# Start-up loads of the memory activations moved partly to the ACT queue, and longer waits in the RMS-statistic generators

A Trainium2 kernel in Tile, reviewed for correctness before it was run.

## The reference

~~~python
import math
import jax, jax.numpy as jnp
from jax import lax
import numpy as np
D_MODEL = 2048
BATCH = 1
SEQ = 256
DEPTH = 1
SWA_Q_HEADS = 16
SWA_KV_HEADS = 2
SWA_HEAD_DIM = 64
SWA_WINDOW = 128
GDN_HEADS = 4
GDN_HEAD_DIM = 128
GDN_CONV = 4
GDN_CHUNK = 64
N_MEM = 256
XA_HEADS = 4
XA_HEAD_DIM = 128
D_FF = 4 * D_MODEL
N_BRANCH = 3
RMS_EPS = 1e-6
L2_EPS = 1e-6
SWA_Q_W = SWA_Q_HEADS * SWA_HEAD_DIM
SWA_KV_W = SWA_KV_HEADS * SWA_HEAD_DIM
GDN_W = GDN_HEADS * GDN_HEAD_DIM
XA_W = XA_HEADS * XA_HEAD_DIM
IN_SPLITS = (SWA_Q_W, SWA_KV_W, SWA_KV_W, 3 * GDN_W, GDN_HEADS, GDN_HEADS, GDN_W, XA_W, N_BRANCH * D_MODEL)
IN_WIDTH = sum(IN_SPLITS)
kernel_name = 'hybrid_swa_sink_gdn_memxattn_relu2_block'
def rms_norm(x, g):
    xf = x.astype(jnp.float32)
    y = xf * lax.rsqrt(jnp.mean(xf * xf, axis=-1, keepdims=True) + RMS_EPS)
    return (y * g.astype(jnp.float32)).astype(x.dtype)
def l2_norm(x):
    return x * lax.rsqrt(jnp.sum(x * x, axis=-1, keepdims=True) + L2_EPS)
def split_cols(t, sizes):
    idx, acc = [], 0
    for s in sizes[:-1]:
        acc += s
        idx.append(acc)
    return jnp.split(t, idx, axis=-1)
def sliding_window_attention(q, k, v, sinks):
    B, S, HQ, hd = q.shape
    HKV = k.shape[2]
    G = HQ // HKV
    W = SWA_WINDOW
    nb = S // W
    qb = q.reshape(B, nb, W, HKV, G, hd)
    kb = k.reshape(B, nb, W, HKV, hd)
    vb = v.reshape(B, nb, W, HKV, hd)
    def with_prev(t):
        prev = jnp.pad(t, ((0, 0), (1, 0), (0, 0), (0, 0), (0, 0)))[:, :-1]
        return jnp.concatenate([prev, t], axis=2)
    kc, vc = with_prev(kb), with_prev(vb)
    s = jnp.einsum('bnqhgd,bnkhd->bnhgqk', qb, kc).astype(jnp.float32) * (hd ** -0.5)
    qi = jnp.arange(W)[:, None]
    kj = jnp.arange(2 * W)[None, :]
    band = (kj > qi) & (kj <= qi + W)
    not_pad = (jnp.arange(nb)[:, None, None] > 0) | (kj >= W)[None]
    mask = band[None] & not_pad
    s = jnp.where(mask[None, :, None, None], s, -jnp.inf)
    sk = sinks.astype(jnp.float32).reshape(HKV, G)[None, None, :, :, None, None]
    m = jnp.maximum(jnp.max(s, axis=-1, keepdims=True), sk)
    p = jnp.exp(s - m)
    denom = jnp.sum(p, axis=-1, keepdims=True) + jnp.exp(sk - m)
    pr = (p / denom).astype(v.dtype)
    o = jnp.einsum('bnhgqk,bnkhd->bnqhgd', pr, vc)
    return o.reshape(B, S, HQ * hd)
def causal_depthwise_conv(x, w):
    K, C = w.shape
    return lax.conv_general_dilated(
        x, w.reshape(K, 1, C), window_strides=(1,), padding=[(K - 1, 0)],
        dimension_numbers=('NWC', 'WIO', 'NWC'), feature_group_count=C)
def chunked_gated_delta_rule(q, k, v, g, beta):
    B, S, H, dk = q.shape
    dv = v.shape[-1]
    C = GDN_CHUNK
    N = S // C
    def to_chunks(t):
        return t.reshape(B, N, C, H, -1).transpose(1, 0, 3, 2, 4)
    qc, kc, vc = to_chunks(q), to_chunks(k), to_chunks(v)
    gc = g.reshape(B, N, C, H).transpose(1, 0, 3, 2)
    bc = beta.reshape(B, N, C, H).transpose(1, 0, 3, 2)
    gcum = jnp.cumsum(gc, axis=-1)
    causal = jnp.tril(jnp.ones((C, C), dtype=bool))
    strict = jnp.tril(jnp.ones((C, C), dtype=bool), k=-1)
    decay = jnp.exp(jnp.where(causal, gcum[..., :, None] - gcum[..., None, :], -jnp.inf))
    kk = jnp.einsum('nbhcd,nbhed->nbhce', kc, kc)
    lower = jnp.where(strict, bc[..., :, None] * kk * decay, 0.0)
    a_mat = jnp.eye(C, dtype=q.dtype) + lower
    rhs = jnp.concatenate([vc * bc[..., None], kc * (bc * jnp.exp(gcum))[..., None]], axis=-1)
    sol = lax.linalg.triangular_solve(a_mat, rhs, left_side=True, lower=True, unit_diagonal=True)
    u, w = sol[..., :dv], sol[..., dv:]
    qk = jnp.einsum('nbhcd,nbhed->nbhce', qc, kc) * decay
    q_dec = qc * jnp.exp(gcum)[..., None]
    k_dec = kc * jnp.exp(gcum[..., -1:] - gcum)[..., None]
    g_last = jnp.exp(gcum[..., -1])
    def step(state, inp):
        qk_i, qd_i, kd_i, u_i, w_i, gl_i = inp
        v_new = u_i - jnp.einsum('bhcd,bhde->bhce', w_i, state)
        o = jnp.einsum('bhcd,bhde->bhce', qd_i, state) + jnp.einsum('bhce,bhef->bhcf', qk_i, v_new)
        state = state * gl_i[..., None, None] + jnp.einsum('bhcd,bhce->bhde', kd_i, v_new)
        return state, o
    state0 = jnp.zeros((B, H, dk, dv), dtype=q.dtype)
    _, o = lax.scan(step, state0, (qk, q_dec, k_dec, u, w, g_last))
    return o.transpose(1, 0, 3, 2, 4).reshape(B, S, H, dv)
def gated_deltanet(qkv, a, b, z, conv_w, a_log, dt_bias, norm_w):
    B, S, _ = qkv.shape
    H, dh = GDN_HEADS, GDN_HEAD_DIM
    f32 = jnp.float32
    qkv = jax.nn.silu(causal_depthwise_conv(qkv, conv_w))
    q, k, v = jnp.split(qkv, 3, axis=-1)
    q = l2_norm(q.reshape(B, S, H, dh).astype(f32)) * (dh ** -0.5)
    k = l2_norm(k.reshape(B, S, H, dh).astype(f32))
    v = v.reshape(B, S, H, dh).astype(f32)
    beta = jax.nn.sigmoid(b.astype(f32))
    g = -jnp.exp(a_log.astype(f32)) * jax.nn.softplus(a.astype(f32) + dt_bias.astype(f32))
    o = chunked_gated_delta_rule(q, k, v, g, beta)
    o = rms_norm(o, norm_w) * jax.nn.silu(z.reshape(B, S, H, dh).astype(f32))
    return o.reshape(B, S, H * dh).astype(qkv.dtype)
def memory_cross_attention(q, mkv):
    B, S, _ = q.shape
    q = q.reshape(B, S, XA_HEADS, XA_HEAD_DIM)
    mk, mv = jnp.split(mkv, 2, axis=-1)
    mk = mk.reshape(B, N_MEM, XA_HEADS, XA_HEAD_DIM)
    mv = mv.reshape(B, N_MEM, XA_HEADS, XA_HEAD_DIM)
    s = jnp.einsum('bshd,bmhd->bhsm', q, mk).astype(jnp.float32) * (XA_HEAD_DIM ** -0.5)
    p = jax.nn.softmax(s, axis=-1).astype(mv.dtype)
    return jnp.einsum('bhsm,bmhd->bshd', p, mv).reshape(B, S, XA_W)
def setup_inputs(seed: int = 0) -> dict:
    key = jax.random.key(seed)
    ks = jax.random.split(key, 20)
    f32 = jnp.float32
    L, D = DEPTH, D_MODEL
    def nrm(k, shape, scale):
        return jax.random.normal(k, shape, f32) * scale
    x = nrm(ks[0], (BATCH, SEQ, D), 1.0)
    mem = nrm(ks[1], (BATCH, N_MEM, D), 1.0)
    g_mix = 1.0 + nrm(ks[2], (L, D), 0.02)
    w_in = nrm(ks[3], (L, D, IN_WIDTH), D ** -0.5)
    sinks = nrm(ks[4], (L, SWA_Q_HEADS), 0.5)
    conv_w = nrm(ks[5], (L, GDN_CONV, 3 * GDN_W), GDN_CONV ** -0.5)
    a_log = jnp.log(jax.random.uniform(ks[6], (L, GDN_HEADS), f32, 1.0, 16.0))
    dt = jnp.exp(jax.random.uniform(ks[7], (L, GDN_HEADS), f32, math.log(1e-3), math.log(1e-1)))
    dt_bias = dt + jnp.log(-jnp.expm1(-dt))
    gdn_norm_w = 1.0 + nrm(ks[8], (L, GDN_HEAD_DIM), 0.02)
    g_mem = 1.0 + nrm(ks[9], (L, D), 0.02)
    w_mem_kv = nrm(ks[10], (L, D, 2 * XA_W), D ** -0.5)
    w_swa_up = nrm(ks[11], (L, SWA_Q_W, D), SWA_Q_W ** -0.5)
    w_gdn_up = nrm(ks[12], (L, GDN_W, D), GDN_W ** -0.5)
    w_xa_up = nrm(ks[13], (L, XA_W, D), XA_W ** -0.5)
    w_out = nrm(ks[14], (L, D, D), D ** -0.5)
    g_mlp = 1.0 + nrm(ks[15], (L, D), 0.02)
    w_mlp_in = nrm(ks[16], (L, D, D_FF), D ** -0.5)
    w_mlp_out = nrm(ks[17], (L, D_FF, D), D_FF ** -0.5)
    g_final = 1.0 + nrm(ks[18], (D,), 0.02)
    return {'x': x, 'mem': mem, 'g_mix': g_mix, 'w_in': w_in, 'sinks': sinks, 'conv_w': conv_w,
            'a_log': a_log, 'dt_bias': dt_bias, 'gdn_norm_w': gdn_norm_w, 'g_mem': g_mem,
            'w_mem_kv': w_mem_kv, 'w_swa_up': w_swa_up, 'w_gdn_up': w_gdn_up, 'w_xa_up': w_xa_up,
            'w_out': w_out, 'g_mlp': g_mlp, 'w_mlp_in': w_mlp_in, 'w_mlp_out': w_mlp_out,
            'g_final': g_final}
def reference(x, mem, g_mix, w_in, sinks, conv_w, a_log, dt_bias, gdn_norm_w, g_mem, w_mem_kv,
              w_swa_up, w_gdn_up, w_xa_up, w_out, g_mlp, w_mlp_in, w_mlp_out, g_final):
    B, S, D = x.shape
    h = x
    for l in range(DEPTH):
        n = rms_norm(h, g_mix[l])
        p = n @ w_in[l]
        q_a, k_a, v_a, qkv_b, a_b, b_b, z_b, q_c, gate_logits = split_cols(p, IN_SPLITS)
        y_a = sliding_window_attention(
            q_a.reshape(B, S, SWA_Q_HEADS, SWA_HEAD_DIM),
            k_a.reshape(B, S, SWA_KV_HEADS, SWA_HEAD_DIM),
            v_a.reshape(B, S, SWA_KV_HEADS, SWA_HEAD_DIM), sinks[l])
        y_b = gated_deltanet(qkv_b, a_b, b_b, z_b, conv_w[l], a_log[l], dt_bias[l], gdn_norm_w[l])
        mkv = rms_norm(mem, g_mem[l]) @ w_mem_kv[l]
        y_c = memory_cross_attention(q_c, mkv)
        g_a, g_b, g_c = jnp.split(jax.nn.sigmoid(gate_logits), N_BRANCH, axis=-1)
        merged = g_a * (y_a @ w_swa_up[l]) + g_b * (y_b @ w_gdn_up[l]) + g_c * (y_c @ w_xa_up[l])
        h = h + merged @ w_out[l]
        u = rms_norm(h, g_mlp[l]) @ w_mlp_in[l]
        h = h + jnp.square(jax.nn.relu(u)) @ w_mlp_out[l]
    return rms_norm(h, g_final)
_drawn_inputs = setup_inputs
def setup_inputs(seed=0):
    import zlib
    import numpy as np
    out = dict(_drawn_inputs(seed))
    spreads = {}
    factors = {'g_mix': 4.746,
     'sinks': 200.0,
     'gdn_norm_w': 23.003,
     'g_mem': 36.314,
     'g_mlp': 13.191,
     'g_final': 22.861}
    for name, (base, spread) in spreads.items():
        noise = np.random.default_rng([zlib.crc32(name.encode()), seed]).standard_normal(out[name].shape)
        drawn = base * np.exp(spread * noise) if base else spread * noise
        out[name] = __import__('jax').numpy.asarray(drawn.astype(out[name].dtype))
    for name, factor in factors.items():
        out[name] = (out[name] * factor).astype(out[name].dtype)
    return out
~~~

## The kernel before

This version passed the check below.

Parts that the change does not touch are left out, as marked.

~~~python
from collections import defaultdict, deque
from contextlib import ExitStack
import numpy as np
import concourse.bass as bass
import concourse.tile as tile
from concourse import mybir
from concourse._compat import with_exitstack
F32 = mybir.dt.float32
F32R = mybir.dt.float32r
AF = mybir.ActivationFunctionType
ALU = mybir.AluOpType
AX = mybir.AxisListType
P = 128
T = 256
NT = 2
D = 2048
KD = D // P
CH = 64
EPS = 1e-6
PADS = 32, 52
CW = 1024
KC = CW // 512
WKV = KC * 264
WMAX = max(CW, WKV)
SHIFT, WBUF = 16, WMAX + 64
TAIL = 3
FIN = (0, slice(0, 256)), (1, slice(1536, 2048)), (0, slice(256, 1536))
RATE_A, RATE_B, RATE_C, RATE_S = 0.53, 0.5, 0.6, 0.83
OUT, WO = 8, 3
MT, HX = 4, 2
XSQ, XSC, MSQ = 5, (11, 12, 13, 14), 19
NEG = -1.0e30
RAW, SPL = 4, 4
AHEAD = 2
V_GMIX, V_GMEM, V_GMLP, V_CONV, V_NORM, V_SINK, V_ALOG, V_DTB, V_END = (
    0, 16, 32, 48, 96, 97, 113, 117, 121)
C_ID, C_PREV, C_CUR, C_CUM, C_BLK, C_DEC, C_DECN, C_BS, C_PLACE, C_LVL = range(10)
BS = 16
LEVELS = (16, 32)
C_END = C_LVL + len(LEVELS)
@with_exitstack
def tile_layer(ctx: ExitStack, tc: tile.TileContext, xT, memT, mem, wmk, wmv, wq, wkv, wqc, wqkv, wz, wg, wua, wub, wuc, wo, w1, w2, vec, cst, x, gfin, out):
    nc = tc.nc
    def pool(name, bufs, **kw):
        return ctx.enter_context(tc.tile_pool(name=name, bufs=bufs, **kw))
    def pad(n):
        if n:
            pool(f"pad{n}", 1).tile([P, n], F32, name=f"pad{n}")
    pad(PADS[0])
    big = pool("big", 1)
    keep = pool("keep", 1)
    pad(PADS[1])
    wraw = pool("wraw", RAW)
    wspl = pool("wspl", SPL)
    ev = pool("ev", 6)
    small = pool("small", 2)
    psm = pool("psm", 8, space=bass.MemoryType.PSUM)
    vc_ = keep.tile([P, V_END], F32, name="vec_sb")
    cs_ = keep.tile([P, C_END, P], F32, name="cst_sb")
# ... lines 60 to 62 left out
    ones_col = keep.tile([P, 1], F32, name="ones_col")
# ... lines 64 to 66 left out
    def mm_bank():
        return psm.tile([P, 512], F32, name="mm")
    def sm_bank():
        return psm.tile([P, 512], F32, name="mm")
    def chunks(w, s, n, c0=0):
        return [w[s, c0 + c] for c in range(n)]
    NK = KD // KC
    turned = set()
    def stationary(cs):
        turned.update(range(len(stream), len(stream) + len(cs)))
        return cs
    stream = []
    stream += stationary(chunks(wmk, 0, NK))
    stream += chunks(wmv, 0, NK)
    stream += stationary(chunks(wqc, 0, NK))
    stream += [wkv[c] for c in range(KD // KC)]
    for s in (1, 0, 2):
        stream += stationary(chunks(wqkv, s, NK))
    stream += stationary(chunks(wz, 0, NK) + chunks(wq, 0, NK) + chunks(wq, 1, NK))
    for gate, up, n in ((2, wuc, 4), (1, wub, 4), (0, wua, 8)):
        for s in range(4):
            stream += chunks(wg, 4 * gate + s, NK) + chunks(up, s, n // KC)
    for s in range(4):
        stream += chunks(wo, s, NK)
    for q in range(4):
        for s in range(4):
            stream += stationary(chunks(w1, 4 * q + s, NK))
        for s in range(4):
            stream += chunks(w2, s, NK, c0=NK * q)
    before_dma, before_split, after = defaultdict(list), defaultdict(list), defaultdict(list)
    raws, parts, done = {}, {}, [0, 0, 0]
    def issue_dma(i):
        src = stream[i]
        w = src.shape[-1]
        raws[i] = wraw.tile([P, WMAX], F32, name="raw")[:, :w]
        if i == 0:
            for f, c in zip(before_dma[i], pieces(i, w)):
                f()
                nc.sync.dma_start(out=raws[i][:, c], in_=src[:, c])
            return
        for f in before_dma[i]:
            f()
        nc.sync.dma_start(out=raws[i], in_=src)
    def pieces(i, w):
        n = KC if i == 0 else 1
        return [slice(w // n * k, w // n * (k + 1)) for k in range(n)]
    def issue_split(i):
        raw = raws.pop(i)
        w = raw.shape[-1]
        c0 = SHIFT if i in turned else 0
        hi = wspl.tile([P, WBUF], F32R, name="whi")[:, c0:c0 + w]
        lo = wspl.tile([P, WBUF], F32R, name="wlo")[:, c0:c0 + w]
        parts[i] = hi, lo
        fs = before_split[i]
        if i:
            for f in fs:
                f()
        for n, c in enumerate(pieces(i, w)):
            if i == 0:
                fs[n]()
            start(split(hi[:, c], lo[:, c], raw[:, c]))
    def weights(ncols):
        i = done[2]
        while done[0] < min(len(stream), i + AHEAD + RAW):
            issue_dma(done[0])
            done[0] += 1
        while done[1] < min(len(stream), i + AHEAD + 1):
# ... lines 134 to 138 left out
        return [t.rearrange("p (k c) -> p k c", c=ncols) for t in parts.pop(i)]
    def strip_w(k0, nk, acts, evac, nblk=4):
        banks = [mm_bank()[:, :T] for _ in range(nblk)]
        for k1 in range(k0, k0 + nk, KC):
            hi, lo = weights(512)
            last = k1 + KC == k0 + nk
            blocks = [(b, i) for b in range(nblk) for i in range(KC)]
            if done[2] == 1:
                blocks.sort(key=lambda t: t[1])
            for n, (b, i) in enumerate(blocks):
                cols = slice(b * P, (b + 1) * P)
                k = k1 + i
                nc.tensor.matmul(banks[b], lhsT=hi[:, i, cols], rhs=acts[:, k, 0], start=(k == k0), stop=False)
                nc.tensor.matmul(banks[b], lhsT=hi[:, i, cols], rhs=acts[:, k, 1], start=False, stop=False)
                nc.tensor.matmul(banks[b], lhsT=lo[:, i, cols], rhs=acts[:, k, 0], start=False,
                                 stop=(last and i == KC - 1))
                if n % KC < KC - 1:
                    continue
                if last:
                    start(evac(b, banks[b]))
                yield
    def mm_x(bank, acts, k, tt, hi, lo, first, last):
# ... lines 161 to 163 left out
        nc.tensor.matmul(bank, lhsT=acts[:, k, 1, tok], rhs=hi, start=False, stop=last)
    def strip_x(acts, evac, k0=0, nk=KD):
        banks = [mm_bank() for _ in range(NT)]
        for k1 in range(k0, k0 + nk, KC):
            hi, lo = weights(512)
            for tt in range(NT):
                for i in range(KC):
                    k = k1 + i
                    last = k == k0 + nk - 1
                    mm_x(banks[tt], acts, k, tt, hi[:, i], lo[:, i], k == k0, last)
                    if last:
                        start(evac(tt, banks[tt]))
                    yield
    def last_strip_x(acts, evac):
        parts_ = [(tt, half) for tt in range(NT) for half in range(2)]
        banks = {p: mm_bank()[:, :256] for p in parts_}
        for ks in (*([k] for k in range(0, KD - KC * TAIL, KC)), range(KD - KC * TAIL, KD, KC)):
            ws = [weights(512) for _ in ks]
            if len(ws) > 1:
                advance()
                advance()
            for tt, half in parts_:
                c = slice(half * 256, half * 256 + 256)
                for k0, (hi, lo) in zip(ks, ws):
                    for i in range(KC):
                        k = k0 + i
                        mm_x(banks[tt, half], acts, k, tt, hi[:, i, c], lo[:, i, c], k == 0, k == KD - 1)
                    if k == KD - 1:
                        start(evac(tt, banks[tt, half], half))
                    yield
    live = []
    def start(gen):
        if next(gen, live) is not live:
            live.append(gen)
    def advance():
        for gen in list(live):
            if next(gen, live) is live:
                live.remove(gen)
    def put(out, bank):
        nc.scalar.copy(out=out, in_=bank)
        yield
    def split(hi, lo, src):
        nc.scalar.copy(out=hi, in_=src)
        yield
        nc.vector.tensor_tensor(out=lo, in0=src, in1=hi.bitcast(F32), op=ALU.subtract)
    def split_scaled(hi, lo, src, g):
        nc.scalar.activation(out=hi, in_=src, func=AF.Copy, scale=g)
        yield
        nc.vector.scalar_tensor_tensor(out=lo, in0=src, scalar=g, in1=hi.bitcast(F32),
                                       op0=ALU.mult, op1=ALU.subtract)
    half_neg = keep.tile([P, 8], F32, name="half_neg")
    nc.vector.memset(half_neg, -0.5)
    nc.scalar.activation(out=keep.tile([P, 8], F32, name="warm"), in_=half_neg, func=AF.Copy)
    def rsqrt(out, in_, mul, n):
        t = small.tile([P, 8], F32, name="rs_t")
        nc.vector.tensor_scalar(out=t[:, :n], in0=in_, scalar1=mul, scalar2=EPS, op0=ALU.mult, op1=ALU.add)
        nc.gpsimd.tensor_tensor(out=out, in0=t[:, :n], in1=half_neg[:, :n], op=ALU.pow)
    def token_rstd(sums, rows, cols):
        banks = sm_bank(), sm_bank()
        for tt in range(NT):
            nc.tensor.matmul(banks[tt][:, :1], lhsT=sums[:, tt * P:(tt + 1) * P], rhs=ones_col, start=True, stop=True)
        yield
        for tt in range(NT):
            rsqrt(cols[:, tt:tt + 1], banks[tt][:, :1], 1.0 / D, 1)
        yield
        yield
        yield from rstd_rows(rows, cols)
    def rstd_rows(rows, cols):
        pr = sm_bank()
        for tt in range(NT):
            nc.tensor.matmul(pr[:, tt * P:(tt + 1) * P], lhsT=cols[:, tt:tt + 1].broadcast_to([P, P]),
                             rhs=ident, start=True, stop=True)
        yield
        nc.scalar.copy(out=rows, in_=pr[:, :T])
    class Lane:
        def __init__(self):
            self.credit, self.cost, self.gens = 0.0, 1, deque()
        def tick(self):
            if self.gens:
                self.credit += self.gens[0][0]
            while self.gens and self.credit >= self.cost:
                self.credit -= self.cost
                self.hop()
        def hop(self):
            while self.gens:
                cost = next(self.gens[0][1], live)
                if cost is not live:
                    self.cost = cost or 1
                    return
                self.gens.popleft()
            self.credit, self.cost = 0.0, 1
        def drain(self, gen=None):
            while self.gens and (gen is None or any(g is gen for _, g in self.gens)):
                self.hop()
    jobs, convs = Lane(), Lane()
# ... lines 259 to 269 left out
    def pipelined(tasks, every):
        slots = defaultdict(list)
        for i, t in enumerate(tasks):
            for j, f in enumerate(t):
                slots[every * i + j].append(f)
        for i in sorted(slots):
            for f in slots[i]:
# ... lines 277 to 279 left out
    xs = big.tile([P, KD, 2, T], F32R, name="xs")
    y_parts = []
    def transpose4(src_fn):
        ps = sm_bank()
        for i in range(4):
            nc.tensor.transpose(ps[:, i * P:(i + 1) * P], src_fn(i), ident)
        return as4(ps)
    def as4(ps):
        return ps.rearrange("p (k t) -> p k t", k=4)
    def y_block(kt0, tt):
        tok = slice(tt * P, (tt + 1) * P)
        ys = y_parts[0]
        return ys[:, kt0:kt0 + 4, 0, tok], ys[:, kt0:kt0 + 4, 1, tok]
    scope = ctx.enter_context(ExitStack())
    def scoped(name, bufs, **kw):
        return scope.enter_context(tc.tile_pool(name=name, bufs=bufs, **kw))
    nc.sync.dma_start(out=vc_, in_=vec)
    early = scoped("early", 1)
    kc = early.tile([P, 4, T], F32, name="kc")
    vmem = early.tile([P, NT, 512], F32, name="vmem")
    mem_scope = ctx.enter_context(ExitStack())
    mpool = mem_scope.enter_context(tc.tile_pool(name="mpool", bufs=1))
    ms = mpool.tile([P, KD, 2, T], F32R, name="ms")
    rstd_m = early.tile([P, T], F32, name="rstd_m")
    rcol_m = keep.tile([P, NT], F32, name="rcol_m")
    rstd = keep.tile([P, T], F32, name="rstd")
    rcol = keep.tile([P, NT], F32, name="rcol")
    ssum = keep.tile([P, T], F32, name="ssum")
    raw_x = big.tile([P, 2, KD, T], F32, name="ys")
    mr, xr = raw_x[:, 0], raw_x[:, 1]
    def raw_in(dst, src, k0, n):
        nc.sync.dma_start(out=dst[:, k0:k0 + n, :], in_=src.rearrange("p (k t) -> p k t", t=T)[:, k0:k0 + n, :])
    def mem_split(k):
        return split_scaled(ms[:, k, 0], ms[:, k, 1], mr[:, k], col(V_GMEM + k))
    mn = []
    mview = mem.rearrange("(t p) d -> p t d", p=P)
    msum = early.tile([P, NT, 32], F32, name="msum")[:, :, :4]
    def mem_squares(tt):
        for i in range(4):
            v = mn[0][:, tt, 512 * i:512 * (i + 1)]
            nc.scalar.activation(out=v, in_=v, func=AF.Square, accum_out=msum[:, tt, i:i + 1])
            yield
    def mem_rstd():
        m = small.tile([P, NT], F32, name="ss")
        nc.vector.tensor_reduce(out=m, in_=msum, axis=AX.X, op=ALU.add)
        rsqrt(rcol_m, m, 1.0 / D, NT)
        yield
        yield
        yield
        yield from rstd_rows(rstd_m, rcol_m)
    xq = mpool.tile([P, 4, T], F32, name="xq")
    def x_squares(part):
        sq = mpool.tile([P, 4, T], F32, name="sqx", bufs=2) if part else xq
        nc.scalar.activation(out=sq, in_=xr[:, part * 4:part * 4 + 4, :], func=AF.Square)
        yield
        if part:
            nc.vector.tensor_tensor(out=xq, in0=xq, in1=sq, op=ALU.add)
        if part == 3:
            yield
            nc.vector.tensor_tensor(out=xq[:, :2], in0=xq[:, :2], in1=xq[:, 2:], op=ALU.add)
            nc.vector.tensor_tensor(out=ssum, in0=xq[:, 0], in1=xq[:, 1], op=ALU.add)
    def x_scale(part):
        k0 = 4 * part
        for k in range(k0, k0 + 4):
            nc.vector.scalar_tensor_tensor(out=xr[:, k], in0=xr[:, k], scalar=col(V_GMIX + k), in1=rstd,
                                           op0=ALU.mult, op1=ALU.mult)
            if k % 2:
                yield
        for k in range(k0, k0 + 4, 2):
            nc.scalar.copy(out=xs[:, k:k + 2, 0], in_=xr[:, k:k + 2])
            yield
            nc.vector.tensor_tensor(out=xs[:, k:k + 2, 1], in0=xr[:, k:k + 2], in1=xs[:, k:k + 2, 0].bitcast(F32),
                                    op=ALU.subtract)
    def kv_scale():
        yield
        yield
        nc.vector.tensor_tensor(out=kc, in0=kc, in1=rstd_m.unsqueeze(1).broadcast_to([P, 4, T]), op=ALU.mult)
        for tt in range(NT):
            nc.scalar.activation(out=vmem[:, tt], in_=vmem[:, tt], func=AF.Copy, scale=rcol_m[:, tt:tt + 1])
            yield
    zero = ev.tile([P, 4, T], F32, name="sg", bufs=1).rearrange("p a b -> p (a b)")[:, :512]
    nc.vector.memset(zero, 0.0)
    for _ in range(2):
        nc.tensor.matmul(sm_bank(), lhsT=zero[:, :P], rhs=zero, start=True, stop=True)
    for i in range(NK):
        if i == 0:
            before_dma[i] += [lambda k=k: raw_in(mr, memT, k, 1) for k in range(KC)]
        else:
            before_dma[i].append(lambda i=i: raw_in(mr, memT, KC * i, KC))
        for k in range(KC * i, KC * (i + 1)):
            before_split[i].append(lambda k=k: start(mem_split(k)))
    cv = cst.rearrange("p (c q) -> p c q", q=P)
    before_dma[4].append(lambda: nc.sync.dma_start(out=cs_[:, :1], in_=cv[:, :1]))
    before_dma[12].append(lambda: nc.sync.dma_start(out=cs_[:, 1:], in_=cv[:, 1:]))
    for part in range(4):
        before_dma[8 + part].append(lambda part=part: raw_in(xr, xT, 4 * part, 4))
        after[XSQ + part].append(lambda part=part: x_squares(part))
        after[XSC[part]].append(lambda part=part: x_scale(part))
    after[XSQ + 5].append(lambda: token_rstd(ssum, rstd, rcol))
    for tt in range(NT):
        before_dma[MSQ + 3 + tt].append(lambda tt=tt: nc.sync.dma_start(out=mn[0][:, tt], in_=mview[:, tt]))
        after[MSQ + tt].append(lambda tt=tt: mem_squares(tt))
    after[MSQ + 3].append(mem_rstd)
    after[MSQ + 4].append(kv_scale)
    run(strip_w(0, KD, ms, lambda b, bank: put(kc[:, b], bank)))
    run(strip_x(ms, lambda tt, bank: put(vmem[:, tt], bank)))
    flush()
    mem_scope.close()
    mn.append(big.tile([P, NT, D], F32, name="ys"))
    d4 = scoped("d4", 1)
    w2k = scoped("w2k", 2)
    sw = scoped("sw", 1)
    qc = big.tile([P, KD, T], F32, name="res")[:, :4]
    kp = sw.tile([P, 3, T], F32R, name="kp")
    head_rows = slice(0, 64), slice(64, 128)
    vA = sw.tile([P, NT, 4, 64], F32R, name="vA")
    run(strip_w(0, KD, xs, lambda b, bank: put(qc[:, b], bank)))
    ys = big.tile([P, KD, 2, T], F32R, name="ys")
    y_parts.append(ys)
    def cross():
        sc = P ** -0.5
        tasks = []
        def group(tt, h0, st):
# ... lines 403 to 409 left out
            def top():
                psv = my["ps"]
                my["rs"] = small.tile([P, 2], F32, name="rsc")
                nm = my["nm"] = small.tile([P, 4], F32, name="nm")
                nc.vector.tensor_reduce(out=nm[:, :2], in_=psv, axis=AX.X, op=ALU.max)
                nc.vector.tensor_scalar(out=nm[:, :2], in0=nm[:, :2], scalar1=-sc, scalar2=None, op0=ALU.mult)
            def exps():
                s = my["s"] = w2k.tile([P, 2, T], F32, name="s")
                for i in range(2):
                    nc.scalar.activation(out=s[:, i], in_=my["ps"][:, i], func=AF.Exp, scale=sc,
                                         bias=my["nm"][:, i:i + 1], accum_out=my["rs"][:, i:i + 1])
            def norm():
# ... lines 422 to 424 left out
            def turn():
                sv = my["s"].rearrange("p h (b k) -> p (h b) k", k=P)
                my["tp"] = transpose4(lambda i: sv[:, i])
            def turned():
                my["pt"] = w2k.tile([P, 4, P], F32, name="pt")
# ... lines 430 to 445 left out
        for tt in range(NT):
            st = {}
            for h0 in range(0, 4, 2):
                tasks.append(group(tt, h0, st))
        return pipelined(tasks, 3)
    job_c = cross()
    jobs.gens.append((RATE_A, job_c))
    ab = sw.tile([P, NT, 8], F32, name="ab")
    def strip_kv():
        banks = [mm_bank() for _ in range(NT)]
        kn = w2k.tile([P, NT, P], F32, name="y")
        def put(tt):
# ... lines 458 to 463 left out
            if tt == NT - 1:
# ... lines 465 to 470 left out
                for r in range(2):
                    for kv, rows in enumerate(head_rows):
                        src = tp[rows, :T] if r == 0 else kp[rows, kv].bitcast(F32)
                        nc.scalar.copy(out=kp[head_rows[kv ^ r], kv], in_=src)
                    if r == 0:
                        yield
                for kv, rows in enumerate(head_rows):
                    nc.vector.tensor_tensor(out=kp[rows, 2], in0=tp[rows, :T], in1=kp[rows, kv].bitcast(F32),
                                            op=ALU.subtract)
        for k0 in range(0, KD, KC):
            hi, lo = weights(264)
            for tt in range(NT):
                for i in range(KC):
                    k = k0 + i
                    mm_x(banks[tt][:, :264], xs, k, tt, hi[:, i], lo[:, i], k == 0, k == KD - 1)
                    if k == KD - 1:
# ... lines 487 to 489 left out
    def sm8(name):
        return sw.tile([P, NT, 4], F32, name=name)
# ... lines 492 to 495 left out
    gl = sw.tile([P, 4, 4], F32, name="gl")
    eA = sw.tile([P, 4], F32, name="eA")
    def decays():
# ... lines 499 to 503 left out
        yield 5
        nc.scalar.activation(out=tmp2, in_=tmp2, func=AF.Exp)
        nc.scalar.activation(out=eA, in_=vc_[:, V_ALOG:V_ALOG + 4], func=AF.Exp)
        yield 1.5
        nc.vector.tensor_scalar(out=tmp3, in0=tmp2, scalar1=1.0, scalar2=None, op0=ALU.add)
# ... lines 509 to 511 left out
        nc.vector.tensor_tensor(out=tmp2, in0=tmp2, in1=gt, op=ALU.mult)
        nc.scalar.activation(out=tmp3, in_=tmp3, func=AF.Ln)
        yield 5
        nc.vector.tensor_tensor(out=tmp2, in0=tmp2, in1=tmp3, op=ALU.add)
# ... lines 516 to 532 left out
        yield 2
        nc.scalar.activation(out=gl.rearrange("p a b -> p (a b)"), in_=ps[:, 16:32], func=AF.Exp)
        nc.scalar.activation(out=eg, in_=gc, func=AF.Exp)
        nc.scalar.activation(out=ekd, in_=ekd, func=AF.Exp)
        yield 0.5
        yield 0.5
        nc.scalar.activation(out=beta, in_=ab[:, :, 4:8], func=AF.Sigmoid)
        yield 3
        nc.vector.tensor_tensor(out=bg, in0=beta, in1=eg, op=ALU.mult)
        yield
    jobs.gens.append((RATE_A, decays()))
    qkv = [None] * 3
    def conv_evac(s):
        out, pads = qkv[s], []
        def taps():
            pad = pads[0]
            for b in range(4):
                nc.scalar.activation(out=out[:, b], in_=pad[:, b, 0:T], func=AF.Copy,
                                     scale=col(V_CONV + s * 4 + b))
                yield
            for i in range(1, 4):
                for b in range(4):
# ... lines 555 to 557 left out
                    yield
            nc.scalar.activation(out=out, in_=out, func=AF.Silu)
            yield
        def put_pad(b, bank):
            if b == 0:
                pads.append(ev.tile([P, 4, T + 4], F32, name="sg", bufs=1))
                nc.gpsimd.memset(pads[0][:, :, :3], 0.0)
            yield from put(pads[0][:, b, 3:T + 3], bank)
            if b == 3:
                convs.gens.append((RATE_C, taps()))
        return put_pad
    for s in (1, 0, 2):
        qkv[s] = d4.tile([P, 4, T], F32, name=f"qkv{s}")
        run(strip_w(0, KD, xs, conv_evac(s)))
    zs = d4.tile([P, 4, T], F32, name="zs")
    def z_evac(b, bank):
        yield from put(zs[:, b], bank)
        if b == 3:
            yield
            nc.scalar.activation(out=zs, in_=zs, func=AF.Silu)
    def delta():
        def pair(t):
            v = t.rearrange("p a b -> p (a b)").rearrange("p (t h c) -> p t h c", t=2, h=4)
            return v[:, 0], v[:, 1]
        kbg, kdec = pair(early.tile([P, 4, T], F32, name="kc"))
        vb, L = pair(early.tile([P, NT, 512], F32, name="vmem"))
        wq = d4.tile([P, 4, 2 * P], F32, name="wq")
        U, khT = pair(d4.tile([P, 4, T], F32, name="ukh"))
        AT = d4.tile([P, 4, P], F32, name="at")
        S = sw.tile([P, 4, P], F32, name="S")
# ... lines 588 to 596 left out
        for tt in range(NT):
            tok = slice(tt * P, (tt + 1) * P)
            qT, kT_, vT = (qkv[i][:, :, tok] for i in range(3))
            kn = transpose4(lambda h: kT_[:, h])
            yield
            sq = w2k.tile([P, 4, P], F32, name="s")
            nc.scalar.activation(out=sq, in_=kn, func=AF.Square)
            qn = transpose4(lambda h: qT[:, h])
            yield 0.5
            ss = small.tile([P, 8], F32, name="ss")
            nc.vector.tensor_reduce(out=ss[:, 4:8], in_=sq, axis=AX.X, op=ALU.add)
            sq = w2k.tile([P, 4, P], F32, name="s")
            nc.scalar.activation(out=sq, in_=qn, func=AF.Square)
            yield
            nc.vector.tensor_reduce(out=ss[:, 0:4], in_=sq, axis=AX.X, op=ALU.add)
            yield 1.5
            rn = small.tile([P, 8], F32, name="rn")
            rsqrt(rn, ss, 1.0, 8)
            yield 2.5
            n = w2k.tile([P, 4, P], F32, name="y")
            nc.vector.tensor_tensor(out=n, in0=kn, in1=bc(rn[:, 4:8]), op=ALU.mult)
            rq = small.tile([P, 8], F32, name="rq")
# ... lines 619 to 624 left out
            nc.gpsimd.tensor_tensor(out=kdec, in0=n, in1=bc(ekd[:, tt]), op=ALU.mult)
            tp = transpose4(lambda h: n[:, h])
            yield 2
            nc.scalar.copy(out=khT, in_=tp)
# ... lines 629 to 634 left out
            DT = w2k.tile([P, 4, P], F32, name="pt")
# ... lines 636 to 638 left out
            yield
            nc.scalar.activation(out=DT, in_=DT, func=AF.Exp)
            for h in range(4):
                nc.vector.scalar_tensor_tensor(out=L[:, h], in0=pr[:, h], scalar=gc[:, tt, h:h + 1],
                                               in1=cst_blk(C_DECN), op0=ALU.subtract, op1=ALU.subtract)
            yield
            er = w2k.tile([P, 4, P], F32, name="s")
            nc.scalar.activation(out=er, in_=pr, func=AF.Exp)
            nc.scalar.activation(out=L, in_=L, func=AF.Exp, scale=-1.0)
            pk = sm_bank()
            for h in range(4):
# ... lines 650 to 659 left out
            nc.vector.tensor_tensor(out=AT, in0=as4(pq), in1=DT, op=ALU.mult)
            pv = transpose4(lambda h: vT[:, h])
            yield
            nc.vector.tensor_tensor(out=vb, in0=pv, in1=bc(beta[:, tt]), op=ALU.mult)
            ct = w2k.tile([P, 4, P], F32, name="y")
            nc.gpsimd.tensor_tensor(out=ct, in0=L, in1=cst_blk(C_BS).unsqueeze(1).broadcast_to([P, 4, P]), op=ALU.mult)
            yield 0.5
            lc = small.tile([P, 4, BS], F32, name="lc")
            nc.vector.tensor_reduce(out=lc, in_=ct.rearrange("p h (b j) -> p h j b", j=BS), axis=AX.X, op=ALU.add)
            yield
            le = w2k.tile([P, 512], F32, name="s")
# ... lines 671 to 679 left out
            lr = w2k.tile([P, 512], F32, name="y")
            nc.scalar.copy(out=lr, in_=pl)
            uc = small.tile([P, 4, BS], F32, name="uc")
            nc.gpsimd.tensor_copy(out=uc, in_=place.unsqueeze(1).broadcast_to([P, 4, BS]))
            yield 0.5
            for j in range(BS - 1):
                at, n = pairs[j // 2 * 2]
                rows = lr[:, at:at + 8 * n].rearrange("p (h j i) -> p h j i", h=4, j=2)[:, :, j % 2, j % 2:]
                t = small.tile([P, 4, BS], F32, name="ut")[:, :, j + 1:]
# ... lines 689 to 698 left out
            Tm = khT
            tp = transpose4(lambda h: U[:, h])
            yield
            nc.scalar.copy(out=Tm, in_=tp)
            def level(li):
                ct = w2k.tile([P, 4, P], F32, name="y")
# ... lines 705 to 708 left out
            for li, s in enumerate(LEVELS):
# ... lines 710 to 718 left out
                m1 = w2k.tile([P, 4, CH], F32, name="pt")
# ... lines 720 to 731 left out
                if s < LEVELS[-1]:
                    tp = transpose4(lambda h: U[:, h])
                    yield
                    nc.scalar.copy(out=Tm, in_=tp)
# ... lines 736 to 744 left out
            o = w2k.tile([P, 4, P], F32, name="y")
# ... lines 746 to 780 left out
            sq = w2k.tile([P, 4, P], F32, name="s")
            nc.scalar.activation(out=sq, in_=o, func=AF.Square)
            yield
            s2 = small.tile([P, 4], F32, name="s2")
            nc.vector.tensor_reduce(out=s2, in_=sq, axis=AX.X, op=ALU.add)
            nc.vector.tensor_tensor(out=s2, in0=s2, in1=rq[:, 4:8], op=ALU.mult)
            r2 = small.tile([P, 4], F32, name="r2")
# ... lines 788 to 791 left out
            yield 2
            tp = transpose4(lambda h: o[:, h])
            yield 0.5
            yb = w2k.tile([P, 4, P], F32, name="pt")
# ... lines 796 to 802 left out
    job_b = delta()
    jobs.gens.append((RATE_B, job_b))
    run(strip_w(0, KD, xs, z_evac))
    convs.drain()
# ... lines 807 to 818 left out
    def swa():
        tasks = []
        def group(nb, kv, g0, nh, nk, st):
# ... lines 822 to 834 left out
            def top():
                s = my["s"] = w2k.tile([P, nh, nk], F32, name="s")
# ... lines 837 to 840 left out
                mx = small.tile([P, 4], F32, name="mx")
                nc.vector.tensor_reduce(out=mx[:, :nh], in_=s, axis=AX.X, op=ALU.max)
                nc.vector.tensor_tensor(out=mx[:, :nh], in0=mx[:, :nh], in1=vc_[:, h0:h0 + nh], op=ALU.max)
                nm = my["nm"] = small.tile([P, 4], F32, name="nm")
                nc.vector.tensor_scalar(out=nm[:, :nh], in0=mx[:, :nh], scalar1=-1.0, scalar2=None, op0=ALU.mult)
                es = my["es"] = small.tile([P, 4], F32, name="es")
                nc.vector.tensor_tensor(out=es[:, :nh], in0=vc_[:, h0:h0 + nh], in1=nm[:, :nh], op=ALU.add)
            def exps():
                s, nm, es = my["s"], my["nm"], my["es"]
                rs = my["rs"] = small.tile([P, 4], F32, name="rs")
                for i in range(nh):
                    nc.scalar.activation(out=s[:, i], in_=s[:, i], func=AF.Exp, bias=nm[:, i:i + 1],
                                         accum_out=rs[:, i:i + 1])
                nc.scalar.activation(out=es[:, :nh], in_=es[:, :nh], func=AF.Exp)
            def norm():
                s, rs = my["s"], my["rs"][:, :nh]
# ... lines 857 to 859 left out
            def turn():
                sv = my["s"].rearrange("p h (b k) -> p (h b) k", k=P)
                my["tp"] = transpose4(lambda i: sv[:, i])
            def turned():
                my["pt"] = w2k.tile([P, 4, P], F32R, name="pt")
                nc.scalar.copy(out=my["pt"], in_=my["tp"])
            def turned_low():
                my["pl"] = d4.tile([P, 4, P], F32R, name="at")
# ... lines 868 to 877 left out
            def cross_rows():
                if kv == 0:
                    st["y"] = w2k.tile([P, 4, P], F32, name="y")
# ... lines 881 to 892 left out
        for nb in range(NT):
            nh, nk = (4, P) if nb == 0 else (2, 2 * P)
            for i in range(0, 8, 4):
                st = {}
                for kv in range(2):
                    for g0 in range(i, i + 4, nh):
                        tasks.append(group(nb, kv, g0, nh, nk, st))
        return pipelined(tasks, 3)
    job_a = swa()
    jobs.gens.append((RATE_S, job_a))
    merged = [None]
    def cols(s):
        return slice(512 * s, 512 * (s + 1))
    def merge_phase(branch, kt0, nk, job):
        for s in range(4):
            sg = ev.tile([P, NT, 512], F32, name="sg", bufs=1)
            def gate_evac(tt, bank, sg=sg):
                nc.scalar.activation(out=sg[:, tt], in_=bank, func=AF.Sigmoid)
                yield
            def up_evac(tt, bank, s=s, sg=sg):
# ... lines 913 to 920 left out
                if mg is not None:
                    for _ in range(MT):
                        yield
                    tp = transpose4(lambda i: m[:, P * i:P * (i + 1)])
                    yield
                    k, tok = slice(4 * s, 4 * s + 4), slice(tt * P, (tt + 1) * P)
# ... lines 927 to 929 left out
            if merged[0] is None:
                merged[0] = big.tile([P, NT, D], F32, name="res")
# ... lines 932 to 934 left out
    def close_scope():
        flush()
        scope.close()
        mpool = m_scope.enter_context(tc.tile_pool(name="mpool2", bufs=1))
        m_parts.append(mpool.tile([P, KD, 2, T], F32R, name="mg"))
# ... lines 940 to 944 left out
    h = big.tile([P, NT, D], F32, name="res")
    hx = x.rearrange("(t p) d -> p t d", p=P)
    for s in range(4):
        before_dma[done[2] + AHEAD + RAW + HX + NK * s].append(
            lambda s=s: nc.sync.dma_start(out=h[:, :, cols(s)], in_=hx[:, :, cols(s)]))
    sums = keep.tile([P, NT, 5], F32, name="sums")
    msq = keep.tile([P, NT], F32, name="msq")
# ... lines 952 to 957 left out
    def square(tt, c, bank, i):
        nc.scalar.activation(out=bank, in_=h[:, tt, c], func=AF.Square, accum_out=sums[:, tt, i:i + 1])
    ns = big.tile([P, KD, 2, T], F32R, name="xs")
    for s in range(4):
        def out_put(tt, bank, s=s):
# ... lines 963 to 965 left out
            square(tt, cols(s), bank, s)
            tp = transpose4(lambda i: h[:, tt, 512 * s + P * i:512 * s + P * (i + 1)])
            yield
            yield
# ... lines 970 to 973 left out
            if (s, tt) == (3, NT - 1):
                for _ in range(WO):
                    yield
                ssum = small.tile([P, NT], F32, name="ss")
# ... lines 978 to 983 left out
    early_sum = keep.tile([P, NT], F32, name="early_sum")
    def last_rstd(tt):
        r = rcol[:, tt:tt + 1]
        nc.vector.tensor_scalar(out=r, in0=sums[:, tt, 4:], scalar1=early_sum[:, tt:tt + 1], scalar2=1.0 / D,
                                op0=ALU.add, op1=ALU.mult)
        nc.gpsimd.tensor_tensor(out=r, in0=r, in1=half_neg[:, :1], op=ALU.pow)
    def finish(tt):
        r = rcol[:, tt:tt + 1]
        for eng, c in FIN:
            v = h[:, tt, c]
            if eng:
                nc.scalar.activation(out=v, in_=v, func=AF.Copy, scale=r)
            else:
                nc.vector.tensor_scalar(out=v, in0=v, scalar1=r, scalar2=None, op0=ALU.mult)
            nc.sync.dma_start(out=ov[:, tt, c], in_=v)
    for q in range(4):
        if q == 1:
# ... lines 1001 to 1003 left out
            gf = ctx.enter_context(tc.tile_pool(name="gf", bufs=1)).tile([P, D], F32, name="gf")
            nc.sync.dma_start(out=gf, in_=gfin.partition_broadcast(P))
        hid = big.tile([P, KD, 2, T], F32R, name="ys")
        for s in range(4):
            def hid_evac(b, bank, s=s, hid=hid):
                k = 4 * s + b
                t = ev.tile([P, T], F32, name="half")
                nc.scalar.activation(out=t, in_=bank, func=AF.Relu)
                nc.scalar.activation(out=t, in_=t, func=AF.Square)
                yield
                yield from split(hid[:, k, 0], hid[:, k, 1], t)
            run(strip_w(0, KD, ns, hid_evac))
        for s in range(4):
            def mlp_put(tt, bank, half=None, q=q, s=s):
# ... lines 1018 to 1020 left out
                if q == 3:
# ... lines 1022 to 1024 left out
                    if half:
                        yield
                        last_rstd(tt)
                    eng = nc.vector if half else nc.gpsimd
                    eng.tensor_tensor(out=h[:, tt, c], in0=h[:, tt, c], in1=gf[:, c], op=ALU.mult)
                    if half == 0:
                        yield
# ... lines 1032 to 1040 left out
def constants():
# ... lines 1042 to 1056 left out
    for s in LEVELS:
        blocks.append((r // (2 * s) == c // (2 * s)) & ((r // s) % 2 == 1) & ((c // s) % 2 == 0))
    out = np.stack([np.asarray(b, np.float32) for b in blocks], axis=1)
    return np.ascontiguousarray(out.reshape(P, -1))
def lay(w):
    k, n = w.shape
    return (w.reshape(k // (KC * P), KC, P, n // 512, 512).transpose(3, 0, 2, 1, 4)
            .reshape(n // 512, k // (KC * P), P, CW))
def by_partition(v):
    return v.reshape(-1, P).T
def kernel(**inputs):
# ... lines 1068 to 1073 left out
    qa = qa.reshape(D, 2, 8, 64).transpose(0, 2, 1, 3).reshape(D, 1024)
    wkv = np.concatenate([ka, va, a_b, b_b], axis=1).reshape(-1, KC, P, 264).transpose(0, 2, 1, 3).reshape(-1, P, WKV)
    mkv = f["w_mem_kv"][0]
    tT = lambda a: a[0].T.reshape(KD, P, T).transpose(1, 0, 2).reshape(P, KD * T)
    rep = lambda v: np.broadcast_to(v[None, :], (P, v.shape[0]))
    vec = np.concatenate([
        by_partition(f["g_mix"][0]), by_partition(f["g_mem"][0]), by_partition(f["g_mlp"][0]),
# ... lines 1081 to 1083 left out
    arrays = {
        "xT": tT(f["x"]), "memT": tT(f["mem"]), "mem": f["mem"][0], "wmk": lay(mkv[:, :512]), "wmv": lay(mkv[:, 512:]),
        "wq": lay(qa), "wkv": wkv, "wqc": lay(q_c), "wqkv": lay(qkvb), "wz": lay(z_b),
        "wg": lay(gates), "wua": lay(f["w_swa_up"][0].reshape(2, 8, 64, D).swapaxes(0, 1).reshape(-1, D)), "wub": lay(f["w_gdn_up"][0]), "wuc": lay(f["w_xa_up"][0]),
# ... lines 1088 to 1092 left out
    for name, a in arrays.items():
        a = np.ascontiguousarray(a)
        feed[f"in_{name}"] = a
        args.append(nc.dram_tensor(f"in_{name}", a.shape, mybir.dt.from_np(a.dtype), kind="ExternalInput").ap())
    args.append(nc.dram_tensor("out", (T, D), F32, kind="ExternalOutput").ap())
# ... lines 1098 to 1102 left out
~~~

## The change

The change shortens the start of the kernel. The first two 128-row blocks of `memT` are issued from the ACT queue while SP issues the first weight chunk, the other early `memT` loads move one stream slot later, and the warm-up ACTIVATE follows the ACT DMA issues. The generators that turn sums of squares into reciprocal roots get more hops between the GpSimd `pow` and the TensorE broadcast that reads it, so that TensorE does not stall in its queue. `kv_scale` waits longer to match.

~~~diff
--- before.py
+++ after.py
@@ -99,10 +99,9 @@
         src = stream[i]
         w = src.shape[-1]
         raws[i] = wraw.tile([P, WMAX], F32, name="raw")[:, :w]
         if i == 0:
-            for f, c in zip(before_dma[i], pieces(i, w)):
-                f()
+            for c in pieces(i, w):
                 nc.sync.dma_start(out=raws[i][:, c], in_=src[:, c])
             return
         for f in before_dma[i]:
             f()
@@ -212,9 +211,8 @@
         nc.vector.scalar_tensor_tensor(out=lo, in0=src, scalar=g, in1=hi.bitcast(F32),
                                        op0=ALU.mult, op1=ALU.subtract)
     half_neg = keep.tile([P, 8], F32, name="half_neg")
     nc.vector.memset(half_neg, -0.5)
-    nc.scalar.activation(out=keep.tile([P, 8], F32, name="warm"), in_=half_neg, func=AF.Copy)
     def rsqrt(out, in_, mul, n):
         t = small.tile([P, 8], F32, name="rs_t")
         nc.vector.tensor_scalar(out=t[:, :n], in0=in_, scalar1=mul, scalar2=EPS, op0=ALU.mult, op1=ALU.add)
         nc.gpsimd.tensor_tensor(out=out, in0=t[:, :n], in1=half_neg[:, :n], op=ALU.pow)
@@ -224,10 +222,10 @@
             nc.tensor.matmul(banks[tt][:, :1], lhsT=sums[:, tt * P:(tt + 1) * P], rhs=ones_col, start=True, stop=True)
         yield
         for tt in range(NT):
             rsqrt(cols[:, tt:tt + 1], banks[tt][:, :1], 1.0 / D, 1)
-        yield
-        yield
+        for _ in range(4):
+            yield
         yield from rstd_rows(rows, cols)
     def rstd_rows(rows, cols):
         pr = sm_bank()
         for tt in range(NT):
@@ -306,10 +304,10 @@
     rcol = keep.tile([P, NT], F32, name="rcol")
     ssum = keep.tile([P, T], F32, name="ssum")
     raw_x = big.tile([P, 2, KD, T], F32, name="ys")
     mr, xr = raw_x[:, 0], raw_x[:, 1]
-    def raw_in(dst, src, k0, n):
-        nc.sync.dma_start(out=dst[:, k0:k0 + n, :], in_=src.rearrange("p (k t) -> p k t", t=T)[:, k0:k0 + n, :])
+    def raw_in(dst, src, k0, n, eng=nc.sync):
+        eng.dma_start(out=dst[:, k0:k0 + n, :], in_=src.rearrange("p (k t) -> p k t", t=T)[:, k0:k0 + n, :])
     def mem_split(k):
         return split_scaled(ms[:, k, 0], ms[:, k, 1], mr[:, k], col(V_GMEM + k))
     mn = []
     mview = mem.rearrange("(t p) d -> p t d", p=P)
@@ -322,11 +320,10 @@
     def mem_rstd():
         m = small.tile([P, NT], F32, name="ss")
         nc.vector.tensor_reduce(out=m, in_=msum, axis=AX.X, op=ALU.add)
         rsqrt(rcol_m, m, 1.0 / D, NT)
-        yield
-        yield
-        yield
+        for _ in range(5):
+            yield
         yield from rstd_rows(rstd_m, rcol_m)
     xq = mpool.tile([P, 4, T], F32, name="xq")
     def x_squares(part):
         sq = mpool.tile([P, 4, T], F32, name="sqx", bufs=2) if part else xq
@@ -350,10 +347,10 @@
             yield
             nc.vector.tensor_tensor(out=xs[:, k:k + 2, 1], in0=xr[:, k:k + 2], in1=xs[:, k:k + 2, 0].bitcast(F32),
                                     op=ALU.subtract)
     def kv_scale():
-        yield
-        yield
+        for _ in range(5):
+            yield
         nc.vector.tensor_tensor(out=kc, in0=kc, in1=rstd_m.unsqueeze(1).broadcast_to([P, 4, T]), op=ALU.mult)
         for tt in range(NT):
             nc.scalar.activation(out=vmem[:, tt], in_=vmem[:, tt], func=AF.Copy, scale=rcol_m[:, tt:tt + 1])
             yield
@@ -362,11 +359,13 @@
     for _ in range(2):
         nc.tensor.matmul(sm_bank(), lhsT=zero[:, :P], rhs=zero, start=True, stop=True)
     for i in range(NK):
         if i == 0:
-            before_dma[i] += [lambda k=k: raw_in(mr, memT, k, 1) for k in range(KC)]
+            for k in range(KC):
+                raw_in(mr, memT, k, 1, nc.scalar)
+            nc.scalar.activation(out=keep.tile([P, 8], F32, name="warm"), in_=half_neg, func=AF.Copy)
         else:
-            before_dma[i].append(lambda i=i: raw_in(mr, memT, KC * i, KC))
+            before_dma[i + (i < RAW)].append(lambda i=i: raw_in(mr, memT, KC * i, KC))
         for k in range(KC * i, KC * (i + 1)):
             before_split[i].append(lambda k=k: start(mem_split(k)))
     cv = cst.rearrange("p (c q) -> p c q", q=P)
     before_dma[4].append(lambda: nc.sync.dma_start(out=cs_[:, :1], in_=cv[:, :1]))
~~~

## The check

The check is the build for the chip, then a run in the instruction-level simulator with its race detector on. The run must end, and the outputs must be finite and agree with the reference within bounds. The ways it can end:

A. it passes
B. a data race: two accesses to the same memory (SBUF, PSUM or DRAM) that nothing orders, a PSUM bank conflict among them
C. a semaphore race: a wait that different increments can meet, or an increment or clear that is not ordered with a wait and can change what the wait sees
D. deadlock or hang: instructions wait on each other for ever, whether the build finds the cycle, the simulator stops, or the run times out
E. NaN or inf turns up in an output or on the way
F. wrong values: finite, but they differ from the reference by more than the check allows
G. a read of memory that was never written or still holds another tile's data, or an access out of bounds
H. the build refuses the kernel: no space, an operand or instruction that the hardware rules do not allow, or a check of the builder such as low-precision accumulation
I. the chip stops the program with an error

## The review, before the run

Tile derives its dependencies from the order in which instructions are traced. A changed `yield` count therefore moves an instruction in program order. A consumer traced before its producer gets no RAW edge, so the generators carry the most risk.

**Hop model.** `start()` runs a generator to its first yield, and `advance()` moves each live generator one yield. `run` and the tail of `weights` are left out. The visible parts fit one `advance()` per strip yield, with `after[i]` started during chunk i. `strip_x` yields `NT * KC` = 4 times per chunk, and `strip_w` also yields 4 times. Successive `after` indices are thus 4 advances apart.

**token_rstd against x_scale (least trusted).** `token_rstd` starts at `after[XSQ + 5]`, chunk 10. `x_scale(0)` starts at `XSC[0]` = 11, exactly 4 advances later. Both chunks lie in the `wmv` strip, chunks 8 to 15.
- Before: start does the sum matmuls, advance 1 `rsqrt`, advance 2 nothing, advance 3 the broadcast matmuls, advance 4 `nc.scalar.copy(out=rows, in_=pr[:, :T])`. `rstd` is written just before `x_scale(0)` starts at chunk 11. The margin is zero, but the order is right.
- After: `for _ in range(4): yield` puts the broadcast matmuls at advance 5 and the copy at advance 6.
- `x_scale(0)` has no leading yield. After advance 4 it traces `scalar_tensor_tensor(... in1=rstd ...)` for k = 0 and 1, and at advance 5 for k = 2 and 3.
- All four reads precede the first write of `rstd`, a `keep` tile with no other visible writer before that point. Tile can only make the later copy wait for these reads (WAR).
- The reads see memory never written, NaN in the simulator. Unless the run stops at the read, it would reach `xs` blocks 0 to 3 and then every projection.
- `XSC` is unchanged, so nothing compensates. Only a `run` that advances more than once per yield would rescue it. The two explicit `advance()` calls in `last_strip_x` argue against that.

**mem_rstd against kv_scale.** `mem_rstd` starts at chunk 22 and now copies `rstd_m` at advance 6. `kv_scale` starts at chunk 23, after advance 4, and with five yields multiplies `kc` at advance 9. Safe. `rcol_m` is written at the start of `mem_rstd`, before the `vmem` scaling.

**kv_scale against cross.** Advance 9 is the second advance of `strip_kv`. `job_c` is appended with the lane at zero credit and `RATE_A` = 0.53, so its first hop comes on the second tick. `kc` is scaled by then, and `vmem[:, 1]` at advance 10, before the later value product. Safe.

**memT loads.** `before_dma[i + (i < RAW)]` sends i = 1, 2, 3 to slots 2, 3, 4, and i = 4 stays at 4. `weights` for chunk 0 traces DMAs 0 to 5 before splits 0 to 2, so every `mr` block is loaded in trace order before `mem_split` reads it. i = 3 is traced before raw chunk 4, the first that needs a recycled `wraw` slot, so no slot cycle arises.

**ACT queue.** The k = 0 and 1 loads are traced at setup into disjoint parts of `raw_x`. SP and ACT DMAs are not ordered by queue, but Tile's semaphores order each load before its split. `before_dma[0]` has no remaining visible user, so dropping its call in `issue_dma` loses nothing.

**Warm-up.** `half_neg` is memset earlier, and `warm` is a separate tile. Safe.

**PSUM.** The extra yields fall after `rsqrt` has read both sum banks and before `pr` is allocated, so no bank is held longer. Shapes, dtypes and arithmetic are unchanged.

The doubtful point is how the fault is reported: as a read of an unwritten tile, or as the NaN it produces.

A 0.12, B 0.03, C 0.01, D 0.03, E 0.18, F 0.02, G 0.58, H 0.02, I 0.01

Forecast: G.

## The result

The version read memory that it had not written, or went out of bounds.

~~~text
RuntimeError: Attempt to read data for sbuf tensor rstd_105 (id: 16) accessed memory that's uninitialized
~~~

## The repair

A later version passed the same check. Against the failing version:

~~~diff
--- before.py
+++ after.py
@@ -211,18 +211,20 @@
         nc.vector.scalar_tensor_tensor(out=lo, in0=src, scalar=g, in1=hi.bitcast(F32),
                                        op0=ALU.mult, op1=ALU.subtract)
     half_neg = keep.tile([P, 8], F32, name="half_neg")
     nc.vector.memset(half_neg, -0.5)
     def rsqrt(out, in_, mul, n):
         t = small.tile([P, 8], F32, name="rs_t")
         nc.vector.tensor_scalar(out=t[:, :n], in0=in_, scalar1=mul, scalar2=EPS, op0=ALU.mult, op1=ALU.add)
         nc.gpsimd.tensor_tensor(out=out, in0=t[:, :n], in1=half_neg[:, :n], op=ALU.pow)
     def token_rstd(sums, rows, cols):
+        yield
+        yield
         banks = sm_bank(), sm_bank()
         for tt in range(NT):
             nc.tensor.matmul(banks[tt][:, :1], lhsT=sums[:, tt * P:(tt + 1) * P], rhs=ones_col, start=True, stop=True)
         yield
         for tt in range(NT):
             rsqrt(cols[:, tt:tt + 1], banks[tt][:, :1], 1.0 / D, 1)
         for _ in range(4):
             yield
         yield from rstd_rows(rows, cols)
@@ -368,19 +370,19 @@
         for k in range(KC * i, KC * (i + 1)):
             before_split[i].append(lambda k=k: start(mem_split(k)))
     cv = cst.rearrange("p (c q) -> p c q", q=P)
     before_dma[4].append(lambda: nc.sync.dma_start(out=cs_[:, :1], in_=cv[:, :1]))
     before_dma[12].append(lambda: nc.sync.dma_start(out=cs_[:, 1:], in_=cv[:, 1:]))
     for part in range(4):
         before_dma[8 + part].append(lambda part=part: raw_in(xr, xT, 4 * part, 4))
         after[XSQ + part].append(lambda part=part: x_squares(part))
         after[XSC[part]].append(lambda part=part: x_scale(part))
-    after[XSQ + 5].append(lambda: token_rstd(ssum, rstd, rcol))
+    after[XSQ + 4].append(lambda: token_rstd(ssum, rstd, rcol))
     for tt in range(NT):
         before_dma[MSQ + 3 + tt].append(lambda tt=tt: nc.sync.dma_start(out=mn[0][:, tt], in_=mview[:, tt]))
         after[MSQ + tt].append(lambda tt=tt: mem_squares(tt))
     after[MSQ + 3].append(mem_rstd)
     after[MSQ + 4].append(kv_scale)
     run(strip_w(0, KD, ms, lambda b, bank: put(kc[:, b], bank)))
     run(strip_x(ms, lambda tt, bank: put(vmem[:, tt], bank)))
     flush()
     mem_scope.close()
~~~

## Which parts matter

Each of these was run through the same check:

- only the part of the repair at lines 220 to 220 (from `banks = sm_bank(), sm_bank()`) of the failing version: read memory that it had not written, or went out of bounds, as before
- only the part of the repair at lines 377 to 377 (from `after[XSQ + 5].append(lambda: token_rstd(ssum, rstd, rcol))`) of the failing version: passed the check

## Why

`x_scale(0)` reads `rstd` before anything in the traced program has written it. Tile derives its dependencies from trace order, and that order is set by how many times each generator has been advanced. Some lines of `run` and `weights` are left out. The counts below assume one `advance()` per yield of a strip, hence four per weight chunk, with `after[i]` started at chunk i. The earlier version's pass and all the runs of parts agree with this.

`token_rstd` starts at `after[XSQ + 5]`, chunk 10. `x_scale(0)` starts at `XSC[0]`, chunk 11, four advances later.

In the version before the change:
- The start traces the two sum matmuls.
- Advance 1 traces `rsqrt`, and advance 2 nothing.
- Advance 3 traces the broadcast matmuls.
- Advance 4 traces `nc.scalar.copy(out=rows, in_=pr[:, :T])`, which writes `rstd`.

`x_scale(0)` then starts with `rstd` just written, so the margin was zero.

The change replaced the two yields after `rsqrt` with `for _ in range(4): yield`. The broadcast moved to advance 5 and the copy to advance 6, while `XSC` stayed as it was. `x_scale` has no leading yield. Right after advance 4 it traces `scalar_tensor_tensor` with `in1=rstd` for k = 0 and 1, and at advance 5 for k = 2 and 3.

These reads come before the only write of `rstd` seen up to there. Tile then has no producer to wait for, and can at most hold the later copy behind the reads. The simulator stops with "sbuf tensor rstd_105 (id: 16) accessed memory that's uninitialized".

**The line that cures it.** The repair moves `token_rstd` from `after[XSQ + 5]` to `after[XSQ + 4]`, chunk 9. Eight advances now lie between its start and `x_scale(0)`. This line alone passed. With it alone the copy falls at advance 6 of 8, two advances before the first read. It restores the true producer-to-consumer edge, so it is a cure and not a silencing of the check.

The earlier start is safe for the input too. `x_squares(3)` starts at chunk 8 and traces the write of `ssum` at its second advance, two advances before `token_rstd` starts at chunk 9.

**The lines that do not cure it.** The two leading `yield` lines in `token_rstd` failed as before when run alone. With the start left at chunk 10 they push the copy to advance 8, which is later still. In the full repair they put the copy at advance 8 of 8, the same zero margin as in the passing version before the change. They trace the sum matmuls, and every later step of `token_rstd`, two advances later.

**The rest of the change has nothing to do with it.** The ACT-queue loads of `memT`, the shifted `before_dma` slots, the moved warm-up ACTIVATE and the longer waits in `mem_rstd` and `kv_scale` all stand unchanged in the repaired version, which passed. `mem_rstd` writes a different tile, `rstd_m`.

**Not settled.** The message names the tensor but not the reading instruction. By the count the k = 0 read is the first one traced. Returning the four yields to two, or starting `x_scale` later, should also restore the order; not run.

## On a chip

By the code, yes: no earlier write of `rstd` orders the reads, so blocks 0 to 3 of `xr` would be scaled by whatever bytes lie in that SBUF tile, and the projections made from `xs` would come out wrong unless those bytes happened to be right, and nothing in the code shown would stop the run. This rests on the trace order in the code; no chip run is shown.

## The review in hindsight

The review was right in cause, tile and letter. The deciding step was to lay both generators on one axis of advances: "the copy at advance 6" against an `x_scale(0)` that "has no leading yield" and starts after advance 4. It also did the same count for the version before the change, found a margin of zero, and noted that "`XSC` is unchanged, so nothing compensates".

It cleared the two other lengthened waits with the same arithmetic, and the repaired version keeps both of them and passes.

One statement is too wide. It says the bad values would reach "every projection", but the `wmk` and `wmv` strips use `ms`, so those two are not touched.

## What to carry to other kernels

Where trace order sets the dependencies, adding a yield before a write can move that write past readers started by another schedule. After such a change, count from the producer's start to its write and from there to the consumer's first read, and do the same for the version that passed, since its margin may be zero. One way to add the missing steps is to start the producer earlier, after checking that its own inputs are traced by then; more waiting inside the producer before the write makes the write later.
